# A change to a kernel

A Trainium2 kernel in Tile. Each change is traced through the code before it is run; then its result is given, and at the end why.

## The inputs

From the reference program:

~~~python
D_MODEL = 1024
BATCH = 1
SEQ = 512
DEPTH = 2
GRID_W = 64
CTX_LEN = 256
N_MIXERS = 2
N_MLA = (DEPTH + 1) // 2
N_HYENA = DEPTH // 2
MLA_HEADS = 16
QK_NOPE = 64
QK_ROPE = 32
QK_DIM = QK_NOPE + QK_ROPE
V_HEAD = 64
Q_LORA = 512
KV_LORA = 256
ROPE_THETA = 10000.0
Q_BLOCK = 128
HY_BANDS = 16
HY_POS_DIM = 1 + 2 * HY_BANDS
HY_FILTER_HIDDEN = 64
HY_DECAY_SLOW = math.log(100.0) / 1.5
HY_DECAY_FAST = math.log(100.0) / 0.3
HY_FILTER_INIT = 0.02
D_FF = 2816
EPS = 1e-6
F32 = jnp.float32
DEPTH_2 = 1
SSM_WIDTH = D_MODEL // 2
SSM_GROUP_SIZE = 16
SSM_GROUPS = SSM_WIDTH // SSM_GROUP_SIZE
SSM_STATE = 64
DT_MIN = 1e-3
DT_MAX = 1e-1
POOL_WIDTH = D_MODEL // 2
POOL_WINDOWS = (2, 4, 8, 16)
POOL_GROUPS = len(POOL_WINDOWS)
POOL_GROUP = POOL_WIDTH // POOL_GROUPS
N_IN = 2 * SSM_WIDTH + 2 * POOL_WIDTH + 2 * D_MODEL
_drawn_inputs = setup_inputs
def setup_inputs(seed=0):
    out = dict(first_inputs(seed))
    for name, value in second_inputs(seed + 1).items():
        if name != "x":
            out[name + "_2"] = value
    return out
def setup_inputs(seed=0):
    import zlib
    import numpy as np
    out = dict(_drawn_inputs(seed))
    spreads = {}
    factors = {'mla_g_q': 8.0,
     'hy_b_out': 8.0,
     'ffn_conv_b': 2.734,
     'b_in_2': 7.982,
     'ssm_log_dt_2': 45.384,
     'ssm_lam_re_2': 64.0,
     'ssm_lam_im_2': 38.432,
     'ssm_b_re_2': 54.736,
     'ssm_b_im_2': 58.968,
     'ssm_c_re_2': 56.36,
     'ssm_c_im_2': 55.88,
     'ssm_b_glu_2': 54.767}
    for name, (base, spread) in spreads.items():
        noise = np.random.default_rng([zlib.crc32(name.encode()), seed]).standard_normal(out[name].shape)
        drawn = base * np.exp(spread * noise) if base else spread * noise
        out[name] = jnp.asarray(drawn.astype(out[name].dtype))
    for name, factor in factors.items():
        out[name] = (out[name] * factor).astype(out[name].dtype)
    return out
~~~

## The kernel

This version passes the check below. Parts that the changes do not touch are left out, as marked.

~~~python
import math
from contextlib import ExitStack
import numpy as np
import concourse.bass as bass
import concourse.tile as tile
from concourse import mybir
F32 = mybir.dt.float32
F32R = mybir.dt.float32r
AF = mybir.ActivationFunctionType
ALU = mybir.AluOpType
AX = mybir.AxisListType
PSUM = bass.MemoryType.PSUM
DRAM = bass.MemoryType.DRAM
D = 1024
L = 512
LC = 256
KT = 8
# ... lines 18 to 21 left out
QK_SCALE = 1.0 / math.sqrt(96)
# ... lines 23 to 33 left out
for _n, _w in [
    ("nmix", 16), ("nffn", 16), ("gq", 4), ("gkv", 2), ("hbin", 24), ("hcw", 72), ("hcb", 24),
    ("hbout", 8), ("fcw", 264), ("fcb", 88), ("fing", 8), ("ng2", 8), ("bin2", 32), ("ssmd", 4),
    ("bglu", 4), ("pscale", 4), ("fng2", 8), ("modb", 96),
# ... lines 38 to 40 left out
NVEC = _off
def _cols(v):
    return np.asarray(v).reshape(-1, 128).T
def host_inputs(inp):
    f = lambda n: np.asarray(inp[n])
    out = {}
    out["xT"] = f("x")[0].T.reshape(8, 128, 512)
    out["ctxT"] = f("ctx")[0].T.reshape(8, 128, 256)
    out["c2"] = np.stack([_cols(f("c")[0]), _cols(f("c_ctx"))], axis=2).reshape(128, 16)
    out["crow"] = f("c").reshape(1, 1024)
    vecs = {
        "nmix": _cols(f("norm_mix_g")), "nffn": _cols(f("norm_ffn_g")), "gq": _cols(f("mla_g_q")),
        "gkv": _cols(f("mla_g_kv")), "hbin": _cols(f("hy_b_in")), "hcw": _cols(f("hy_conv_w")),
# ... lines 54 to 56 left out
        "pscale": _cols(f("pool_scale_2")), "fng2": _cols(f("final_norm_g_2")), "modb": _cols(f("mod_b")),
    }
    out["vecs"] = np.concatenate([vecs[n] for n in VEC], axis=1)
    def blocks(w, kt):
        k, n = w.shape
        nm = n // 128
        a = w.reshape(kt, 128, nm, 128).transpose(2, 0, 1, 3).reshape(nm * kt, 128, 128)
# ... lines 64 to 70 stand in the diff
    rot = np.concatenate([np.arange(8, 16), np.arange(0, 8), np.arange(24, 32), np.arange(16, 24)])
    pe = wdkv[:, 256:]
    out["wdkv"] = blocks(np.concatenate([wdkv[:, :256], pe[:, rot], pe[:, rot], pe, pe], axis=1), 8)
    wuq = f("mla_w_uq")[0].reshape(512, 16, 96)
    wuq = np.concatenate([wuq, wuq[:, :, 64:][:, :, rot]], axis=2).reshape(512, 2048)
    out["wuq"] = blocks(wuq, 4)
    out["wuk"] = blocks(f("mla_w_uk")[0], 2)
    out["wuv"] = f("mla_w_uv")[0].reshape(2, 128, 4, 256).transpose(2, 1, 0, 3).reshape(4, 128, 512)
# ... lines 79 to 82 left out
    for l in range(2):
        b = blocks(wup[l], 8).reshape(2, 22, 128, 1024).transpose(1, 0, 2, 3)
        up.append(b.reshape(44, 128, 1024))
        for hf in range(2):
            dn.append(blocks(wdn[l][hf * 1408:(hf + 1) * 1408], 11))
# ... lines 88 to 90 left out
    for q, e in enumerate(((), (0,), (1, 2), (3, 4, 5, 6, 7))):
        order += [16 + 2 * q, 8 + 2 * q, 17 + 2 * q, 9 + 2 * q] + list(e)
    out["hyin"] = blocks(f("hy_w_in")[0], 8)[order]
    out["hyout"] = blocks(f("hy_w_out")[0], 8)
    out["fw1"] = f("hy_f_w1")[0]
    out["fw2"] = f("hy_f_w2")[0]
    out["fw3"] = f("hy_f_w3")[0]
    out["fvec"] = np.stack([f("hy_f_b1")[0], f("hy_f_freq1")[0], f("hy_f_b2")[0], f("hy_f_freq2")[0]], axis=1)
    out["decay"] = f("hy_decay")
    out["dbias"] = f("hy_d_bias")
# ... lines 101 to 115 left out
    def hc(a):
# ... lines 117 to 121 left out
def constants():
# ... lines 123 to 134 left out
    qtab = np.concatenate([np.ones((64, L)), cos, sin], axis=0) * QK_SCALE
    ktab = np.concatenate([sin, sin, cos, cos], axis=0)
# ... lines 137 to 142 left out
    out["zT"] = z.T.astype(np.float32)
    out["negt"] = (-t).reshape(128, 4).astype(np.float32)
# ... lines 145 to 149 left out
    fw = np.stack([c, s, -c, -s], axis=0).transpose(3, 0, 2, 1).reshape(128, 4, 4, 128)
    fw = np.concatenate([fw[:, 0], fw[:, 1], fw[:, 2, 2:], fw[:, 3, 2:]], axis=1).reshape(128, 1536)
    iv = (np.stack([c, s], axis=0) / 512.0).transpose(1, 0, 2, 3).reshape(128, 1024)
    out["fwt"] = fw.astype(np.float32)
    out["ivt"] = iv.astype(np.float32)
    out["ident"] = np.eye(128, dtype=np.float32)
# ... lines 156 to 158 left out
    out["rcnt"] = np.concatenate(rc).astype(np.float32).reshape(1, 2048)
    return out
def build(nc, tc, A, dbg=None):
    dbg = dbg or {}
    es = ExitStack()
    pe, act, dve = nc.tensor, nc.scalar, nc.vector
    def dump(name, ap):
        if name in dbg:
            nc.sync.dma_start(out=dbg[name], in_=ap)
    const = es.enter_context(tc.tile_pool(name="const", bufs=1))
    wp = es.enter_context(tc.tile_pool(name="wp", bufs=4))
    dram = es.enter_context(tc.tile_pool(name="dram", bufs=1, space=DRAM))
    vecs = const.tile([128, NVEC], F32, name="vecs")
    ident = const.tile([128, 128], F32, name="ident")
    ones = const.tile([128, 128], F32, name="ones")
    epst = const.tile([128, 1], F32, name="epst")
    mods = const.tile([128, 96], F32, name="mods")
# ... lines 176 to 183 stand in the diff
        o = VEC[name][0] + i
        return vecs[:, o:o + n]
    def low(n):
        return tc.high_priority(offset=-n)
    def opool(es_, name, bufs, **kw):
        if "space" not in kw:
            kw["reuse_waits"] = "tile"
        return es_.enter_context(tc.tile_pool(name=name, bufs=bufs, **kw))
    class Stream:
        def __init__(self, src, name, width=1024, ahead=1):
            self.src, self.name, self.blk, self.w, self.ahead = src, name, {}, width, ahead
        def load(self, b):
            if b in self.blk or b >= self.src.shape[0]:
                return
            w = self.w
            raw = wp.tile([128, w], F32, name=f"r_{self.name}_{b}", tag="raw")
            nc.sync.dma_start(out=raw, in_=self.src[b])
            hi = wp.tile([128, w], F32R, name=f"h_{self.name}_{b}", tag="whi")
            lo = wp.tile([128, w], F32R, name=f"l_{self.name}_{b}", tag="wlo")
            act.activation(hi, raw, AF.Copy)
            dve.tensor_tensor(out=lo, in0=raw, in1=hi.bitcast(F32), op=ALU.subtract)
            self.blk[b] = (hi, lo)
        def block(self, b):
            for i in range(self.ahead + 1):
                self.load(b + i)
            return self.blk[b]
        def unit(self, u):
            hi, lo = self.block(u // 8)
            o = (u % 8) * 128
            return hi[:, o:o + 128], lo[:, o:o + 128]
    def split(dsthi, dstlo, src):
        act.activation(dsthi, src, AF.Copy)
        dve.tensor_tensor(out=dstlo, in0=src, in1=dsthi.bitcast(F32), op=ALU.subtract)
    def mm3(ps, w, a, start, stop):
        pe.matmul(ps, w[0], a[0], start=start, stop=False)
        pe.matmul(ps, w[0], a[1], start=False, stop=False)
        pe.matmul(ps, w[1], a[0], start=False, stop=stop)
    def chunk(ps, ws, u0, acts, sl):
        n = len(acts)
        for k in range(n):
            mm3(ps, ws.unit(u0 + k), (acts[k][0][:, sl], acts[k][1][:, sl]), k == 0, k == n - 1)
    FULL = slice(0, L)
    HALVES = (slice(0, 256), slice(256, 512))
    def lead(pss, ws, u0s, acts):
        n = len(acts)
        for sl in HALVES:
            for k in range(n):
                for ps, u0 in zip(pss, u0s):
                    mm3(ps[:, sl], ws.unit(u0 + k), (acts[k][0][:, sl], acts[k][1][:, sl]), k == 0, k == n - 1)
    def stats(pp, tp, tiles, dim):
        w = tiles[0].shape[-1]
        accs = None
        for k, t in enumerate(tiles):
            sq = tp.tile([128, 256], F32, name=f"sq{k}", tag="sq", bufs=2)[:, :w]
            act.activation(sq, t, AF.Square)
            if accs is None:
                accs = sq
            else:
                a2 = tp.tile([128, 256], F32, name=f"sa{k}", tag="sa", bufs=2)[:, :w]
                dve.tensor_tensor(out=a2, in0=accs, in1=sq, op=ALU.add)
                accs = a2
        ps = pp.tile([128, L], F32, name="ps_st", tag="mm")
        pe.matmul(ps[:, :w], ones, accs, start=True, stop=True)
        sd = tp.tile([128, 256], F32, name="sd", tag="sd", bufs=1)[:, :w]
        act.activation(sd, ps[:, :w], AF.Sqrt, bias=epst, scale=1.0 / dim)
        rs = tp.tile([128, 256], F32, name="rs", tag="rs", bufs=3)[:, :w]
        dve.reciprocal(out=rs, in_=sd)
        return rs
    def affine(tp, t, rs, g, sh, hi, lo):
        w = t.shape[-1]
        y = tp.tile([128, 256], F32, name="ny", tag="ny", bufs=4)[:, :w]
        dve.scalar_tensor_tensor(out=y, in0=t, scalar=g, in1=rs, op0=ALU.mult, op1=ALU.mult)
        if sh is None:
            act.activation(hi, y, AF.Copy)
            dve.tensor_tensor(out=lo, in0=y, in1=hi.bitcast(F32), op=ALU.subtract)
        else:
            act.activation(hi, y, AF.Identity, bias=sh)
            dve.scalar_tensor_tensor(out=lo, in0=y, scalar=sh, in1=hi.bitcast(F32), op0=ALU.add, op1=ALU.subtract)
    def pair_tiles(pool, name, n, w=L, tag=None):
        his = [pool.tile([128, w], F32R, name=f"{name}h{k}", tag=tag or f"{name}h{k}") for k in range(n)]
        los = [pool.tile([128, w], F32R, name=f"{name}l{k}", tag=tag or f"{name}l{k}") for k in range(n)]
        return his, los
    def residual_gemm(pp, ws, acts, evac, u_of=lambda m: m * 8, klead=2, nhalf=2, nxt=None, after=None):
# ... lines 267 to 281 left out
        for i, sl in enumerate(HALVES):
            for m in range(KT - nhalf, KT):
                ps = pp.tile([128, L], F32, name="ps_r", tag="mm")
                chunk(ps[:, :256], ws, u_of(m), acts, sl)
                evac(m, sl, ps[:, :256])
            if after is not None:
                after(sl)
    def M(l, part, k=0, n=8):
        o = l * 48 + part * 8 + k
        return mods[:, o:o + n]
    gM0, gC0, gF0, gM1, gF1, gb1 = [moda[:, 8 * i:8 * i + 8] for i in range(6)]
    shc = moda[:, 48:56]
    def gain(dst, sc, g):
        dve.scalar_tensor_tensor(out=dst, in0=sc, scalar=1.0, in1=g, op0=ALU.add, op1=ALU.mult)
    def mod_row(mpool, cb, n):
        raw = mpool.tile([128, 1024], F32, name="mr", tag="mr", bufs=2)
        nc.sync.dma_start(out=raw, in_=A["modT"][n - 16])
        dve.tensor_tensor_reduce(raw, raw, cb, 1.0, 0.0, ALU.mult, ALU.add, mods[:, n:n + 1])
    def mod_bias(n0, n1):
        dve.tensor_tensor(out=mods[:, n0:n1], in0=mods[:, n0:n1], in1=V("modb", n0, n1 - n0), op=ALU.add)
    def load_cb(mpool):
        cb = mpool.tile([128, 1024], F32, name="cb")
        nc.sync.dma_start(out=cb, in_=A["crow"].broadcast_to([128, 1024]))
        act.activation(cb, cb, AF.Silu)
        return cb
    sc2 = const.tile([128, 16], F32, name="sc2")
    act.activation(sc2, c2, AF.Silu)
    es_a = ExitStack()
    rp = opool(es_a, "rp", 1, side="right")
    tp = opool(es_a, "tp0", 2, side="right")
    x0 = [rp.tile([128, L], F32, name=f"x0_{k}") for k in range(KT)]
    cts = [rp.tile([128, LC], F32, name=f"ct{k}") for k in range(KT)]
    def again(k, name):
        return rp.tile([128, L], F32, name=name, tag=f"x0_{k}")
    def againc(k, name):
# ... lines 317 to 330 stand in the diff
            dve.tensor_scalar(out=n, in0=a, scalar1=1.0 / TWO_PI, scalar2=0.25, op0=ALU.mult, op1=ALU.add)
            dve.tensor_scalar(out=n, in0=n, scalar1=MAGIC, scalar2=None, op0=ALU.add)
        else:
            dve.tensor_scalar(out=n, in0=a, scalar1=1.0 / TWO_PI, scalar2=MAGIC, op0=ALU.mult, op1=ALU.add)
        dve.tensor_scalar(out=n, in0=n, scalar1=MAGIC, scalar2=None, op0=ALU.subtract)
        r = tp.tile(shape, F32, name="rsr" + tag, tag="rsr" + tag, bufs=1)
        dve.scalar_tensor_tensor(out=r, in0=n, scalar=-C1, in1=a, op0=ALU.mult, op1=ALU.add)
        dve.scalar_tensor_tensor(out=r, in0=n, scalar=-C2, in1=r, op0=ALU.mult, op1=ALU.add)
        dve.scalar_tensor_tensor(out=r, in0=n, scalar=-C3, in1=r, op0=ALU.mult, op1=ALU.add)
        if quarter:
            dve.tensor_scalar(out=r, in0=r, scalar1=math.pi / 2, scalar2=None, op0=ALU.add)
        dve.tensor_scalar(out=r, in0=r, scalar1=PI32, scalar2=-PI32, op0=ALU.min, op1=ALU.max)
# ... lines 343 to 349 stand in the diff
            pe.matmul(ps[:64], wgt, src, start=True, stop=True)
            a = tp.tile([64, L], F32, name="fa", bufs=1)
            dve.tensor_scalar(out=a, in0=ps[:64], scalar1=fv[:, 2 * i:2 * i + 1], scalar2=fv[:, 2 * i + 1:2 * i + 2],
                              op0=ALU.add, op1=ALU.mult)
# ... lines 354 to 367 stand in the diff
            pe.matmul(ps[0:1], src[:, 0:1], fw3[:, cs], start=True, stop=True)
            dve.tensor_tensor(out=db[:, cs], in0=ps[0:1], in1=db[:, cs], op=ALU.add)
        w3a = hp.tile([64, 1024], F32, name="w3a")
        dve.tensor_tensor(out=w3a, in0=fw3[:, :1024], in1=fw3[:, 1024:], op=ALU.add)
        dve.tensor_tensor(out=fw3[:, :1024], in0=fw3[:, :1024], in1=fw3[:, 1024:], op=ALU.subtract)
        w3 = (w3a, fw3)
# ... lines 374 to 381 stand in the diff
                w = tp.tile([128, W], F32, name="win", bufs=4)
                act.activation(w, dec, AF.Exp, scale=t["nt"][:, r:r + 1])
                win.append(w)
            for ab in range(2):
                th, tl = [], []
                for r in range(4):
                    ps = pp.tile([128, L], F32, name="psh", tag="mm")
                    pe.matmul(ps[:, :W], src[:, r::4], w3[ab][:, cs], start=True, stop=True)
                    a = tp.tile([128, W], F32, name="ta")
                    dve.tensor_tensor(out=a, in0=ps[:, :W], in1=win[r], op=ALU.mult)
                    if r == 0:
                        dve.tensor_copy(a[0:1, :], db[:, cs])
                    h_ = tp.tile([128, W], F32R, name="tah", bufs=5)
                    l_ = tp.tile([128, W], F32R, name="tal", bufs=5)
# ... lines 396 to 401 stand in the diff
                m = ab
                s = 1 - ab
                for q, (ta, tb), ops in (
                    (0, ([(4 * m, 0), (4 * m + 2, 2)], [(4 * m + 1, 1), (4 * m + 3, 3)]), (ALU.add, ALU.subtract)),
                    (2, ([(4 * m, 0), (8 + 2 * m, 2)], [(4 * s + 1, 1), (9 + 2 * s, 3)]),
                     (ALU.add, ALU.subtract) if ab == 0 else (ALU.subtract, ALU.add)),
                ):
                    ps = pp.tile([128, 2, W], F32, name="pac", tag="mm")
                    acc(ps[:, 0], ta)
                    acc(ps[:, 1], tb)
                    sb = tp.tile([128, W], F32, name="sb")
                    act.activation(sb, ps[:, 1], AF.Copy)
                    for e in range(2):
# ... lines 415 to 526 stand in the diff
    ph.close()
    es_a.close()
    es_o = ExitStack()
    op_ = opool(es_o, "op", 1, side="right")
# ... lines 531 to 536 stand in the diff
    wuv = Stream(A["wuv"], "wuv", width=512, ahead=0)
    vt, Qt, Pt, Tt, Ot = {}, {}, {}, {}, {}
    def proj_v(qr, j):
        uvh, uvl = wuv.block(qr)
        ps = pp.tile([128, L], F32, name="psv", tag="pj")
        js = slice(j * 128, (j + 1) * 128)
        for k in range(2):
            w = slice(k * 256, (k + 1) * 256)
            pe.matmul(ps[:, :256], ckh[k][:, js], uvh[:, w], start=(k == 0), stop=False)
            pe.matmul(ps[:, :256], ckl[k][:, js], uvh[:, w], start=False, stop=False)
            pe.matmul(ps[:, :256], ckh[k][:, js], uvl[:, w], start=False, stop=(k == 1))
        v = ap_.tile([128, 4, 2, 64], F32R, name="v", bufs=12)
        p3 = ps[:, :256].rearrange("p (h d) -> p h d", h=4)
        act.activation(v[:, :, 0, :], p3, AF.Copy)
        dve.tensor_tensor(out=v[:, :, 1, :], in0=p3, in1=v[:, :, 0, :].bitcast(F32), op=ALU.subtract)
        vt[qr, j] = v
    def proj_k(h, part):
        cs = (slice(0, L), KC)[part]
        w_ = cs.stop - cs.start
        psk = pp.tile([128, L], F32, name="psk", tag="pj")
        for k in range(2):
            mm3(psk[:, :w_], wuk.unit(h + k), (ckh[k][:, cs], ckl[k][:, cs]), k == 0, k == 1)
        for e in range(2):
            b = (h + e) % 3
            act.activation(Kh[b][0:64, cs], psk[64 * e:64 * e + 64, :w_], AF.Copy)
            dve.tensor_tensor(out=Kl[b][0:64, cs], in0=psk[64 * e:64 * e + 64, :w_],
                              in1=Kh[b][0:64, cs].bitcast(F32), op=ALU.subtract)
    def proj_q(h):
        psq = pp.tile([128, L], F32, name="psq", tag="pj")
        chunk(psq, wuq, h * 4, cq, FULL)
        qf = ap_.tile([128, L], F32, name="qf", bufs=1)
        dve.tensor_tensor(out=qf, in0=psq, in1=qtab, op=ALU.mult)
        Qh = ap_.tile([128, L], F32R, name="Qh")
        Ql = ap_.tile([128, L], F32R, name="Ql")
        split(Qh, Ql, qf)
        Qt[h] = (Qh, Ql)
    def score(h, i):
        kb = h % 3
        Qh, Ql = Qt[h]
        qs = slice(i * 128, (i + 1) * 128)
        pss = pp.tile([128, 1024], F32, name="pss", tag="sc", bufs=2)
        for ks in (slice(0, L), KC):
# ... lines 579 to 581 left out
        nm = ap_.tile([128, 1], F32, name="nm", bufs=4)
        dve.tensor_reduce(out=nm, in_=pss[:, :NK], axis=AX.X, op=ALU.max, negate=True)
        p = ap_.tile([128, NK], F32, name="p", bufs=8)
        sm = ap_.tile([128, 1], F32, name="sm", bufs=4)
# ... lines 586 to 595 stand in the diff
        for i in range(4):
            pe.transpose(pst[:, i * 128:(i + 1) * 128], Pt[h, i][:, j * 128:(j + 1) * 128], ident)
        pth = ap_.tile([128, L], F32R, name="pth", bufs=4)
        ptl = ap_.tile([128, L], F32R, name="ptl", bufs=4)
        split(pth, ptl, pst)
        Tt[h, j] = (pth, ptl)
    def pv_(h, j):
# ... lines 603 to 606 left out
        pe.matmul(Ot[h], vw, pth, start=(j == 0), stop=False)
        pe.matmul(Ot[h], vw, ptl, start=False, stop=(j == 5))
        if j == 5:
            pso = Ot.pop(h)
# ... lines 611 to 625 stand in the diff
        vq = (h + 2) // 4 if (h % 4 >= 2 and h + 2 < H) else None
        steps = [
            (score, n1, (h + 1, 0)), (proj_q, n2, (h + 2,)), (trans, True, (h, 0)),
            (proj_k, kk, (h + 2, 0)), (trans, True, (h, 1)), (pv_, True, (h, 0)),
            (score, n1, (h + 1, 1)), (trans, True, (h, 2)), (pv_, True, (h, 1)), (trans, True, (h, 3)),
            (proj_v, vq is not None, (vq, 3 * (h % 2))), (pv_, True, (h, 2)),
            (score, n1, (h + 1, 2)), (trans, True, (h, 4)), (pv_, True, (h, 3)),
            (proj_k, kk, (h + 2, 1)), (trans, True, (h, 5)),
# ... lines 634 to 642 stand in the diff
    xp = opool(es, "xp", 1)
    xs = [xp.tile([128, L], F32, name=f"x{k}") for k in range(KT)]
    for k in range(KT):
        nc.sync.dma_start(out=xs[k], in_=A["xT"][k])
    H_ = opool(es, "H", 1)
    tp = opool(es, "tp", 2)
    pp = opool(es, "pp", 6, space=PSUM)
    def tmp(name, dt_=F32, shape=(128, L)):
        return tp.tile(list(shape), dt_, name=name, tag="tmp", bufs=8)
    ph = ExitStack()
    hp = opool(ph, "hpo", 1)
# ... lines 654 to 663 stand in the diff
            dve.scalar_tensor_tensor(out=xs[m][:, sl], in0=ps, scalar=g[:, m:m + 1], in1=xs[m][:, sl],
                                     op0=ALU.mult, op1=ALU.add)
        return ev
    def norm_after(g, sh, his, los):
        def after(sl):
            rs = stats(pp, tp, [t[:, sl] for t in xs], D)
            for k in range(KT):
                affine(tp, xs[k][:, sl], rs, g[:, k:k + 1], sh[:, k:k + 1], his[k][:, sl], los[k][:, sl])
        return after
    up = Stream(A["wup"][0], "up0")
    hh, hl = pair_tiles(H_, "h", KT)
    residual_gemm(pp, Stream(A["wo"], "wo"), list(zip(oh, ol)), resid(M(0, 2)), nxt=up,
                  after=norm_after(gF0, M(0, 3), hh, hl))
    dump("x1", xs[3])
    ph.close()
    es_o.close()
    def conv3(ps, o, w0, w1, w2, b):
        act.activation(o, ps, AF.Identity, scale=w1, bias=b)
        dve.scalar_tensor_tensor(out=o[:, 1:L], in0=ps[:, 0:L - 1], scalar=w0, in1=o[:, 1:L], op0=ALU.mult, op1=ALU.add)
        dve.scalar_tensor_tensor(out=o[:, 0:L - 1], in0=ps[:, 1:L], scalar=w2, in1=o[:, 0:L - 1], op0=ALU.mult, op1=ALU.add)
    def ffn(l, ws, hh, hl, after, nxt, bg):
        ph = ExitStack()
        hp = opool(ph, f"hpf{l}", 1)
        gen = bg(ph)
        hx = list(zip(hh, hl))
        def step(n):
            with low(60):
                for _ in range(n):
                    next(gen, None)
        def fcw(tap, ch):
            return V("fcw", l * 132 + tap * 44 + ch)
        first = [None]
        def pair(p):
            if p == 0:
                psa, psg, first[0] = [pp.tile([128, L], F32, name="psl", tag="mm") for _ in range(3)]
                lead([psa, psg, first[0]], ws, [0, 8, 16], hx)
            else:
                if p == 1:
                    psa = first[0]
                else:
                    psa = pp.tile([128, L], F32, name="psa", tag="mm")
                    chunk(psa, ws, p * 16, hx, FULL)
                psg = pp.tile([128, L], F32, name="psg", tag="mm")
                chunk(psg, ws, p * 16 + 8, hx, FULL)
            oa, og = tmp("oa"), tmp("og")
            for ps, o, ch in ((psa, oa, p), (psg, og, 22 + p)):
                conv3(ps, o, fcw(0, ch), fcw(1, ch), fcw(2, ch), V("fcb", l * 44 + ch))
            act.activation(og, og, AF.Silu)
            dve.tensor_tensor(out=oa, in0=oa, in1=og, op=ALU.mult)
            mh = hp.tile([128, L], F32R, name=f"mh{p}", tag="mh", bufs=12)
# ... lines 714 to 720 stand in the diff
            residual_gemm(pp, wd, ms, resid(M(l, 5)), u_of=lambda m: m * 11, **kw)
        ms = [pair(p) for p in range(12)]
        down(0, ms[:11], nhalf=0)
        ms = ms[11:] + [pair(p) for p in range(12, 22)]
        step(1000)
        down(1, ms, nxt=nxt, after=after)
        ph.close()
# ... lines 728 to 735 stand in the diff
        gain(gF1, M(1, 4), V("nffn", 8, 8))
        dve.tensor_tensor(out=gb1, in0=M(1, 2), in1=V("hbout", 0, 8), op=ALU.mult)
        yield
    hyw = Stream(A["hyin"], "hyin")
    h1, l1 = pair_tiles(H_, "h", KT)
    ffn(0, up, hh, hl, norm_after(gM1, M(1, 0), h1, l1), hyw, bg_mods)
    hh, hl = h1, l1
    dump("mods", mods[:, 16:96])
    dump("x2", xs[3])
    up = Stream(A["wup"][1], "up1")
    def hyena(ws, hh, hl, after, nxt):
        ph = ExitStack()
        hp = opool(ph, "hpy", 1)
        x1t = [hp.tile([128, L], F32, name=f"x1_{i}") for i in range(KT)]
        bi = hp.tile([128, 24], F32, name="bi")
        fx = hp.tile([128, 24, 2], F32, name="fx")
        ph2 = ExitStack()
        hp = opool(ph2, "hpy2", 1)
        ft = wp.tile([128, 1024], F32, name="ft2", tag="raw")
        iv = hp.tile([128, 1024], F32, name="iv")
        nc.sync.dma_start(out=ft, in_=A["fwt"][:, :1024])
        nc.sync.dma_start(out=iv, in_=A["ivt"])
        fth = hp.tile([128, 1024], F32R, name="fth2")
        ftl = hp.tile([128, 1024], F32R, name="ftl2")
        split(fth, ftl, ft)
        hcw = lambda t: V("hcw", t * 24, 24)
        dve.tensor_tensor(out=bi, in0=hcw(0), in1=hcw(1), op=ALU.add)
        dve.tensor_tensor(out=bi, in0=bi, in1=hcw(2), op=ALU.add)
        dve.tensor_tensor(out=bi, in0=bi, in1=V("hbin", 0, 24), op=ALU.mult)
        dve.tensor_tensor(out=bi, in0=bi, in1=V("hcb", 0, 24), op=ALU.add)
        dve.tensor_tensor(out=fx[:, :, 0], in0=hcw(0), in1=V("hbin", 0, 24), op=ALU.mult)
        dve.tensor_tensor(out=fx[:, :, 1], in0=hcw(2), in1=V("hbin", 0, 24), op=ALU.mult)
        hx = list(zip(hh, hl))
# ... lines 769 to 771 left out
        W = 256
# ... lines 773 to 775 left out
        def fft(q, vh, vl):
            t256 = lambda name, tag, bufs=1: hp.tile([128, W], F32, name=name, tag=tag, bufs=bufs)
            hf, cs = q // 2, slice((q % 2) * W, (q % 2) * W + W)
# ... lines 779 to 834 left out
                py = pp.tile([128, 4, 128], F32, name="py", tag="bg", bufs=2)
# ... lines 836 to 848 left out
        for q in range(4):
            vh = hp.tile([128, 4, W], F32R, name="vh", bufs=2)
            vl = hp.tile([128, 4, W], F32R, name="vl", bufs=2)
            for i2 in range(2):
                i = 2 * q + i2
                pv = pp.tile([128, L], F32, name="pv", tag="mm")
# ... lines 855 to 870 left out
                cs = slice(i2 * 128, i2 * 128 + 128)
# ... lines 872 to 876 left out
        hp = opool(ph2, "hpy3", 1)
# ... lines 878 to 888 left out
    hh, hl = h1, l1
# ... lines 890 to 901 left out
    def ssm_prep(ph):
        tp = opool(ph, "tps", 1)
        def big(name, shape=(128, 8, 8, 16)):
# ... lines 905 to 924 left out
        range_sin(tp, un, ang, [128, 16], tag="s")
        range_sin(tp, uc, ang, [128, 16], quarter=True, tag="s")
# ... lines 927 to 935 left out
        dve.reciprocal(out=rd, in_=den)
# ... lines 937 to 996 left out
        for _ in range(3):
# ... lines 998 to 1002 left out
        u0, u1 = [big(n, (128, 16, 32)) for n in ("du0", "du1")]
# ... lines 1004 to 1009 left out
        while n < NJ:
# ... lines 1011 to 1015 left out
            sh = [128, 16, n]
# ... lines 1017 to 1029 left out
    def after2(sl):
        acc = []
        for g in (None, 1):
            a = None
            for k in range(KT):
                sq = tp.tile([128, 256], F32, name=f"sq{k}", tag="sq", bufs=2)
# ... lines 1036 to 1038 left out
                else:
                    a2 = tp.tile([128, 256], F32, name=f"sa{k}", tag="sa", bufs=2)
                    dve.tensor_tensor(out=a2, in0=a, in1=sq, op=ALU.add)
                    a = a2
            ps = pp.tile([128, L], F32, name="ps_st", tag="mm")
# ... lines 1044 to 1050 left out
        rs = []
        for v in (v2, v1):
            act.activation(v, v, AF.Sqrt)
            r = tp.tile([128, 256], F32, name="rs", tag="rs", bufs=3)
# ... lines 1055 to 1064 left out
    ph = ExitStack()
    hp = opool(ph, "hp2", 1)
    hh, hl = h1, l1
    hx = list(zip(hh, hl))
# ... lines 1069 to 1073 left out
        ps = pp.tile([128, L], F32, name="psp", tag="mm")
        chunk(ps, ws, pos_[0], hx, FULL)
        pos_[0] += 8
        act.activation(out, ps, func, bias=V("bin2", m))
    p0 = [pp.tile([128, L], F32, name=f"pl{i}", tag="mm") for i in range(2)]
    lead(p0, ws, [0, 8], hx)
    for m in range(4):
# ... lines 1081 to 1086 left out
        act.activation(ua.rearrange("p s j -> p j s"), ps.rearrange("p (j s) -> p j s", s=T), AF.Identity,
                       bias=V("bin2", m))
# ... lines 1089 to 1178 left out
        ps = pp.tile([128, L], F32, name="psp", tag="mm")
# ... lines 1180 to 1219 left out
        ps = pp.tile([128, L], F32, name="psp", tag="mm")
        chunk(ps, wg, m * 4, list(zip(ygh, ygl)), FULL)
        gt = tmp("gt")
        act.activation(gt, ps, AF.Sigmoid, bias=V("bglu", m))
# ... lines 1224 to 1248 left out
    def after3(sl):
        rs = stats(pp, tp, [t[:, sl] for t in xs], D)
# ... lines 1251 to 1271 left out
~~~

## The check

Each version is built for the chip and then run in the instruction-level simulator with its race detector on. The run must end, and the outputs must be finite and agree with the reference within bounds. A version can fail by a data race, a semaphore race, a deadlock, NaN or inf, wrong values, a read of memory that it has not written, or a refusal by the build. The simulator fills memory that was never written with NaN and refuses most reads of bytes that still belong to an earlier tile. Tile gives a tile its slot at its first write; tiles of one tag take their slots in the order in which the code first writes them, while other ready work may be reordered; a deadlock over slots is found when the kernel is built. The race detector takes semaphore waits and drains, with what follows from them, as order. Queue order serves between TensorE's matmuls and transposes, except in the row-tile case below; on another engine it does not order a compute instruction's write after an earlier compute instruction's read, whatever the distance. It also counts as data races, when nothing orders them, two engines on one PSUM bank and 32-partition quadrant, reads included; two matmuls from different row tiles of one tiling mode into one bank and quadrant; and two Pool instructions in which different Q7 cores both read or both write the same 16 partitions, the cores being counted from each operand's start partition. A wait on an engine's compute instruction covers its earlier compute instructions. Most reads of SBUF or PSUM bytes last written under another tensor's name are refused, padding included.

## Change 1, to the kernel above

~~~diff
--- before.py
+++ after.py
@@ -64,7 +64,7 @@
         a = a.reshape(nm * kt // 8, 8, 128, 128).transpose(0, 2, 1, 3)
         return a.reshape(nm * kt // 8, 128, 1024)
     mw = f("mod_w")
-    out["mod0"] = mw[0][:, :2048].reshape(8, 128, 2, 1024).transpose(0, 2, 1, 3).reshape(16, 128, 1024)
+    out["mod0"] = mw[0][:, :2048].reshape(8, 128, 2, 2, 512).transpose(3, 0, 1, 2, 4).reshape(16, 128, 1024)
     out["modT"] = np.concatenate([mw[0][:, 2048:].T, mw[1].T], axis=0).reshape(80, 128, 1024)
     out["wdq"] = blocks(f("mla_w_dq")[0], 8)
     wdkv = f("mla_w_dkv")[0]
@@ -176,8 +176,6 @@
     moda = const.tile([128, 64], F32, name="moda")
     c2 = const.tile([128, 16], F32, name="c2")
     nc.sync.dma_start(out=c2, in_=A["c2"])
-    nc.sync.dma_start(out=vecs, in_=A["vecs"])
-    nc.sync.dma_start(out=ident, in_=A["ident"])
     nc.gpsimd.memset(ones, 1.0)
     nc.gpsimd.memset(epst, EPS)
     def V(name, i=0, n=1):
@@ -317,14 +315,12 @@
         return rp.tile([128, LC], F32, name=name, tag=f"ct{k}")
     pp = opool(es_a, "pp0", 5, space=PSUM)
     psm = [pp.tile([2, 512], F32, name=f"psm{i}", tag="mm") for i in range(4)]
-    def hyena_inputs(hp):
-        t = {}
-        for n, sh, src in (("zT", [33, L], "zT"), ("fw1", [33, 64], "fw1"), ("fw2", [64, 64], "fw2"),
-                           ("fv", [64, 4], "fvec"), ("nt", [128, 4], "negt"), ("db", [1, 1024], "dbias"),
-                           ("fw3", [64, 2048], "fw3")):
+    def hyena_inputs(hp, t, n1):
+        for n, sh, src in (("zT", [33, L], A["zT"]), ("fw1", [33, 64], A["fw1"]), ("fw2", [64, 64], A["fw2"]),
+                           ("fv", [64, 4], A["fvec"]), ("fw3", [64, 2048], A["fw3"]), ("nt", [128, 4], A["negt"]),
+                           ("db", [1, 1024], A["dbias"]), ("dec", [128, 1024], A["decay"].broadcast_to([128, 1024])))[len(t):n1]:
             t[n] = hp.tile(sh, F32, name=n)
-            nc.sync.dma_start(out=t[n], in_=A[src])
-        return t
+            nc.sync.dma_start(out=t[n], in_=src)
     def range_sin(tp, out, a, shape, quarter=False, tag=""):
         n = tp.tile(shape, F32, name="rsn" + tag, tag="rsn" + tag, bufs=1)
         if quarter:
@@ -343,7 +339,7 @@
         act.activation(out, r, AF.Sin)
     Hd = dram.tile([2, 8, 128, 512], F32, name="Hd")
     def hyena_filter(hp, tp, pp, t):
-        fw3, fv, db = t["fw3"], t["fv"], t["db"]
+        fv = t["fv"]
         src, wgt = t["zT"], t["fw1"]
         for i in range(2):
             ps = pp.tile([128, L], F32, name="psf", tag="mm")
@@ -354,14 +350,9 @@
             g = hp.tile([64, L], F32, name=f"fg{i}")
             range_sin(tp, g, a, [64, L])
             src, wgt = g, t["fw2"]
-        tabs = []
-        for c0, w in ((0, 1024), (1024, 512)):
-            raw = wp.tile([128, w], F32, name="ftr", tag="raw")
-            nc.sync.dma_start(out=raw, in_=A["fwt"][:, c0:c0 + w])
-            hi = wp.tile([128, w], F32R, name="fth", tag="whi")
-            lo = wp.tile([128, w], F32R, name="ftl", tag="wlo")
-            split(hi, lo, raw)
-            tabs += [(hi[:, o:o + 128], lo[:, o:o + 128]) for o in range(0, w, 128)]
+            yield
+        tabs = t["tabs"]
+        fw3, db = t["fw3"], t["db"]
         for hf in range(2):
             cs = slice(hf * 512, hf * 512 + 512)
             ps = pp.tile([128, L], F32, name="psr", tag="mm")
@@ -374,8 +365,7 @@
         W = 256
         for qd in range(4):
             cs = slice(qd * W, qd * W + W)
-            dec = tp.tile([128, W], F32, name="dec", bufs=2)
-            nc.sync.dma_start(out=dec, in_=A["decay"][:, cs].broadcast_to([128, W]))
+            dec = t["dec"][:, cs]
             act.activation(dec, dec, AF.Abs)
             win = []
             for r in range(4):
@@ -396,6 +386,7 @@
                     split(h_, l_, a)
                     th.append(h_)
                     tl.append(l_)
+                yield
                 def acc(ps, terms):
                     for i, (o, r) in enumerate(terms):
                         mm3(ps, tabs[o], (th[r], tl[r]), i == 0, i == len(terms) - 1)
@@ -415,112 +406,176 @@
                         o = tp.tile([128, W], F32, name="ho", bufs=3)
                         dve.tensor_tensor(out=o, in0=ps[:, 0], in1=sb, op=ops[e])
                         nc.sync.dma_start(out=Hd[qd // 2, 2 * (q + e) + ab][:, (qd % 2) * W:(qd % 2) * W + W], in_=o)
+                    yield
     es_f = ExitStack()
     fhp = opool(es_f, "fhp", 1)
     ftp = opool(es_f, "ftp", 2)
     fpp = opool(es_f, "fpp", 3, space=PSUM)
-    fin_ = hyena_inputs(fhp)
-    for n in range(16):
-        raw = wp.tile([128, 1024], F32, name="rmod", tag="raw")
-        nc.sync.dma_start(out=raw, in_=A["mod0"][n])
-        for i in range(2):
-            pe.matmul(psm[2 * (n % 2) + i], sc2[:, 2 * (n // 2):2 * (n // 2) + 2], raw[:, i * 512:(i + 1) * 512],
-                      start=(n < 2), stop=(n >= 14))
-        if n == 9:
-            for k in range(KT):
-                nc.sync.dma_start(out=x0[k], in_=A["xT"][k])
+    fin_ = {}
+    hyena_inputs(fhp, fin_, 4)
+    nc.sync.dma_start(out=vecs, in_=A["vecs"])
+    nc.sync.dma_start(out=ident, in_=A["ident"])
+    filt = hyena_filter(fhp, ftp, fpp, fin_)
+    mraw = {}
+    def mod_load(n0, n1):
+        for n in range(n0, n1):
+            mraw[n] = wp.tile([128, 1024], F32, name="rmod", tag="raw")
+            nc.sync.dma_start(out=mraw[n], in_=A["mod0"][n])
+    def mod_mm(n0, n1):
+        for n in range(n0, n1):
+            k = n % 8
+            for i in range(2):
+                pe.matmul(psm[2 * (n // 8) + i], sc2[:, 2 * k:2 * k + 2], mraw[n][:, i * 512:(i + 1) * 512],
+                          start=(k == 0), stop=(k == 7))
+    scc = const.tile([128, 16], F32, name="scc")
+    def mod_cols(hf):
+        scr = [tp.tile([128, L], F32, name="scr", tag="zf", bufs=3)[0:2] for _ in range(2)]
+        act.activation(scr[0], psm[2 * hf], AF.Copy)
+        dve.tensor_copy(scr[1], psm[2 * hf + 1])
+        pst = pp.tile([128, 16], F32, name="pst0", tag="mm")
+        for n in range(8):
+            pe.transpose(pst[:, 2 * n:2 * n + 2], scr[n // 4][:, (n % 4) * 128:(n % 4 + 1) * 128], ident[0:2, 0:2])
+        pv = pst.rearrange("p (j n s) -> p j s n", j=2, s=2)
+        o = slice(4 * hf, 4 * hf + 4)
+        for s_, g in ((0, gM0), (1, gC0)):
+            d = scc[:, 8 * s_ + 4 * hf:8 * s_ + 4 * hf + 4]
+            dve.tensor_tensor(out=d, in0=pv[:, 1, s_], in1=V("modb", 8 + 4 * hf, 4), op=ALU.add)
+            gain(g[:, o], d, V("nmix", 4 * hf, 4))
+        for s_, dst in ((0, mods[:, o]), (1, shc[:, o])):
+            dve.tensor_tensor(out=dst, in0=pv[:, 0, s_], in1=V("modb", 4 * hf, 4), op=ALU.add)
+    def rstd(tiles, dim):
+        w = tiles[0].shape[-1]
+        acc = None
+        for t in tiles:
+            sq = tp.tile([128, L], F32, name="sqf", tag="sqf", bufs=1)[:, :w]
+            act.activation(sq, t, AF.Square)
+            if acc is not None:
+                a2 = tp.tile([128, L], F32, name="saf", tag="saf")[:, :w]
+                dve.tensor_tensor(out=a2, in0=acc, in1=sq, op=ALU.add)
+                sq = a2
+            acc = sq
+        return rstd_of(acc, dim)
+    def rstd_of(acc, dim):
+        w = acc.shape[-1]
+        ps = pp.tile([128, L], F32, name="ps_st", tag="mm")
+        pe.matmul(ps[:, :w], ones, acc, start=True, stop=True)
+        rs = tp.tile([128, L], F32, name="rsf", tag="rsf", bufs=1)[:, :w]
+        act.activation(rs, ps[:, :w], AF.Sqrt, bias=epst, scale=1.0 / dim)
+        dve.reciprocal(out=rs, in_=rs)
+        return rs
+    def modulate(t, g, sh, hi, lo):
+        z = tp.tile([128, L], F32, name="zf", tag="zf", bufs=3)[:, :t.shape[-1]]
+        act.activation(z, t, AF.Identity, scale=g, bias=sh)
+        split(hi, lo, z)
+    ph = ExitStack()
+    hp = opool(ph, "hp0", 1, side="right")
+    hh, hl = pair_tiles(hp, "h", KT)
+    ch_, cl_ = pair_tiles(hp, "c", KT, LC)
+    hx = list(zip(hh, hl))
+    hc = list(zip(ch_, cl_))
+    ktab = hp.tile([128, L], F32, name="ktab")
+    mod_load(0, 4)
+    next(filt)
+    hyena_inputs(fhp, fin_, 9)
+    fin_["tabs"] = []
+    for c0, w in ((0, 1024), (1024, 512)):
+        raw = wp.tile([128, w], F32, name="ftr", tag="raw")
+        nc.sync.dma_start(out=raw, in_=A["fwt"][:, c0:c0 + w])
+        hi = fhp.tile([128, w], F32R, name=f"fth{c0}")
+        lo = fhp.tile([128, w], F32R, name=f"ftl{c0}")
+        split(hi, lo, raw)
+        fin_["tabs"] += [(hi[:, o:o + 128], lo[:, o:o + 128]) for o in range(0, w, 128)]
+    for k in range(KT):
+        nc.sync.dma_start(out=x0[k], in_=A["xT"][k])
+    mod_mm(0, 4)
+    mod_load(4, 8)
+    next(filt)
+    mod_mm(4, 8)
+    rs = rstd(x0, D)
+    for k in range(KT):
+        dve.tensor_tensor(out=x0[k], in0=x0[k], in1=rs, op=ALU.mult)
+    mod_cols(0)
+    for k in range(4):
+        modulate(x0[k], gM0[:, k:k + 1], M(0, 0, k, 1), hh[k], hl[k])
     for k in range(KT):
         nc.sync.dma_start(out=cts[k], in_=A["ctxT"][k])
-    pst = pp.tile([128, 32], F32, name="pst0", tag="mm")
-    for j in range(2):
-        scr = rp.tile([128, 1024], F32, name="scr", tag="mr", bufs=2)[0:2]
-        for i in range(2):
-            act.activation(scr[:, i * 512:(i + 1) * 512], psm[2 * j + i], AF.Copy)
-        for n in range(8):
-            pe.transpose(pst[:, 16 * j + 2 * n:16 * j + 2 * n + 2], scr[:, n * 128:(n + 1) * 128], ident[0:2, 0:2])
-    pv = pst.rearrange("p (j n s) -> p j s n", j=2, s=2)
-    scc = const.tile([128, 16], F32, name="scc")
-    for s_, dst in ((0, mods[:, 0:8]), (1, shc)):
-        dve.tensor_tensor(out=dst, in0=pv[:, 0, s_], in1=V("modb", 0, 8), op=ALU.add)
-        dve.tensor_tensor(out=scc[:, 8 * s_:8 * s_ + 8], in0=pv[:, 1, s_], in1=V("modb", 8, 8), op=ALU.add)
-    gain(gM0, scc[:, 0:8], V("nmix", 0, 8))
-    gain(gC0, scc[:, 8:16], V("nmix", 0, 8))
-    rsx = [stats(pp, tp, [t[:, sl] for t in x0], D) for sl in HALVES]
-    rsc = stats(pp, tp, cts, D)
-    with low(1200):
-        hyena_filter(fhp, ftp, fpp, fin_)
+    nc.sync.dma_start(out=ktab, in_=A["ropet"][:, L:])
+    for n in range(8, 16):
+        mod_load(n, n + 1)
+        next(filt)
+        mod_mm(n, n + 1)
+        if n == 11:
+            rs = rstd(cts, D)
+            for k in range(KT):
+                dve.tensor_tensor(out=cts[k], in0=cts[k], in1=rs, op=ALU.mult)
+    wdkv = Stream(A["wdkv"], "wdkv")
+    for b in range(3):
+        wdkv.load(b)
+    mod_cols(1)
+    for k in range(4, 8):
+        modulate(x0[k], gM0[:, k:k + 1], M(0, 0, k, 1), hh[k], hl[k])
+    dump("hx", hh[3].bitcast(F32))
+    for k in range(KT):
+        modulate(cts[k], gC0[:, k:k + 1], shc[:, k:k + 1], ch_[k], cl_[k])
+    psx = [pp.tile([128, L], F32, name="psx", tag="mm") for _ in range(3)]
+    for k in range(KT):
+        for m in range(3):
+            mm3(psx[m], wdkv.unit(m * 8 + k), hx[k], k == 0, k == 7)
+        next(filt, None)
+    for _ in filt:
+        pass
     es_f.close()
     es_mla = ExitStack()
     mp = opool(es_mla, "mp", 1)
-    ph = ExitStack()
-    hp = opool(ph, "hp0", 1, side="right")
     qtab = mp.tile([128, L], F32, name="qtab")
-    ktab = hp.tile([128, L], F32, name="ktab")
     nc.sync.dma_start(out=qtab, in_=A["ropet"][:, :L])
-    nc.sync.dma_start(out=ktab, in_=A["ropet"][:, L:])
-    hh, hl = pair_tiles(hp, "h", KT)
-    ch_, cl_ = pair_tiles(hp, "c", KT, LC)
-    for sl, rs in zip(HALVES, rsx):
-        for k in range(KT):
-            affine(tp, x0[k][:, sl], rs, gM0[:, k:k + 1], M(0, 0, k, 1), hh[k][:, sl], hl[k][:, sl])
-    for k in range(KT):
-        affine(tp, cts[k], rsc, gC0[:, k:k + 1], shc[:, k:k + 1], ch_[k], cl_[k])
-    hx = list(zip(hh, hl))
-    hc = list(zip(ch_, cl_))
-    dump("hx", hh[3].bitcast(F32))
-    wdq = Stream(A["wdq"], "wdq")
-    cqf = [again(i, f"cqf{i}") for i in range(4)]
-    pl = [pp.tile([128, L], F32, name="psq", tag="mm") for _ in range(2)]
-    lead(pl, wdq, [0, 8], hx)
-    for m in range(4):
-        if m < 2:
-            ps = pl[m]
-        else:
-            ps = pp.tile([128, L], F32, name="psq", tag="mm")
-            chunk(ps, wdq, m * 8, hx, FULL)
-        act.activation(cqf[m], ps, AF.Copy)
-    with low(1500):
-        cb = load_cb(rp)
-        for i in range(16, 32):
-            mod_row(rp, cb, i)
-        mod_bias(16, 32)
-    wdkv = Stream(A["wdkv"], "wdkv")
     NK = L + LC
-    ckvf = [(again(4 + i, f"ckx{i}"), againc(i, f"ckc{i}")) for i in range(2)]
+    ckvf = [(again(i, f"ckx{i}"), againc(i, f"ckc{i}")) for i in range(2)]
     Kh = [mp.tile([128, NK], F32R, name=f"Kh{i}") for i in range(3)]
     Kl = [mp.tile([128, NK], F32R, name=f"Kl{i}") for i in range(3)]
     ckh, ckl = pair_tiles(mp, "ck", 2, NK)
     cqh, cql = pair_tiles(mp, "cq", 4)
     KC = slice(L, NK)
+    wdq = Stream(A["wdq"], "wdq")
     for m in range(3):
-        psx = pp.tile([128, L], F32, name="psx", tag="mm")
-        chunk(psx, wdkv, m * 8, hx, FULL)
         psc = pp.tile([128, L], F32, name="psc", tag="mm")
         chunk(psc[:, :LC], wdkv, m * 8, hc, slice(0, LC))
-        if m == 0:
-            for sl in HALVES:
-                rs = stats(pp, tp, [t[:, sl] for t in cqf], 512)
-                for k in range(4):
-                    affine(tp, cqf[k][:, sl], rs, V("gq", k), None, cqh[k][:, sl], cql[k][:, sl])
         if m < 2:
-            act.activation(ckvf[m][0], psx, AF.Copy)
+            act.activation(ckvf[m][0], psx[m], AF.Copy)
             act.activation(ckvf[m][1], psc[:, :LC], AF.Copy)
         else:
-            kpx, kpc = again(6, "kpx"), againc(2, "kpc")
-            u0, u1 = again(7, "u0")[0:64], tp.tile([64, L], F32, name="u1", bufs=1)
-            dve.tensor_tensor(out=u0, in0=psx[0:64, :], in1=ktab[0:64, :], op=ALU.mult)
-            dve.tensor_tensor(out=u1, in0=psx[64:128, :], in1=ktab[64:128, :], op=ALU.mult)
+            kpx, kpc = again(2, "kpx"), againc(2, "kpc")
+            u0, u1 = again(3, "u0")[0:64], again(4, "u1")[0:64]
+            dve.tensor_tensor(out=u0, in0=psx[2][0:64, :], in1=ktab[0:64, :], op=ALU.mult)
+            dve.tensor_tensor(out=u1, in0=psx[2][64:128, :], in1=ktab[64:128, :], op=ALU.mult)
             dve.tensor_tensor(out=kpx[64:128], in0=u0, in1=u1, op=ALU.add)
             act.activation(kpc[64:128], psc[64:128, :LC], AF.Copy)
             for i in range(3):
                 split(Kh[i][64:128, :L], Kl[i][64:128, :L], kpx[64:128])
                 split(Kh[i][64:128, KC], Kl[i][64:128, KC], kpc[64:128])
-        if m == 1:
-            for sl in HALVES + (KC,):
-                src = [ckvf[k][1] if sl is KC else ckvf[k][0][:, sl] for k in range(2)]
-                rs = stats(pp, tp, src, 256)
+    acc = None
+    for m in range(4):
+        ps = pp.tile([128, L], F32, name="psq", tag="mm")
+        chunk(ps, wdq, m * 8, hx, FULL)
+        act.activation(cqh[m], ps, AF.Copy, scale=V("gq", m))
+        dve.scalar_tensor_tensor(out=cql[m], in0=ps, scalar=V("gq", m), in1=cqh[m].bitcast(F32),
+                                 op0=ALU.mult, op1=ALU.subtract)
+        sq = tp.tile([128, L], F32, name="sqf", tag="sqf", bufs=1)
+        act.activation(sq, ps, AF.Square)
+        if m:
+            a2 = tp.tile([128, L], F32, name="saf", tag="saf")
+            dve.tensor_tensor(out=a2, in0=acc, in1=sq, op=ALU.add)
+            sq = a2
+        acc = sq
+        if m == 0:
+            for sl, src in ((slice(0, L), [t[0] for t in ckvf]), (KC, [t[1] for t in ckvf])):
+                rs = rstd(src, 256)
                 for k in range(2):
-                    affine(tp, src[k], rs, V("gkv", k), None, ckh[k][:, sl], ckl[k][:, sl])
+                    y = tp.tile([128, L], F32, name="zf", tag="zf", bufs=3)[:, :src[k].shape[-1]]
+                    dve.scalar_tensor_tensor(out=y, in0=src[k], scalar=V("gkv", k), in1=rs, op0=ALU.mult, op1=ALU.mult)
+                    split(ckh[k][:, sl], ckl[k][:, sl], y)
+    rs = rstd_of(acc, 512)
+    dve.tensor_tensor(out=qtab, in0=qtab, in1=rs, op=ALU.mult)
     cq = list(zip(cqh, cql))
     dump("cq", cqh[1].bitcast(F32))
     dump("ck", ckh[1].bitcast(F32))
@@ -531,6 +586,8 @@
     ph = ExitStack()
     pp = opool(ph, "ppa", 1, space=PSUM)
     ap_ = opool(ph, "ap", 2)
+    rowp = opool(ph, "rowp", 1)
+    cb = load_cb(rowp)
     O = [op_.tile([128, L], F32, name=f"O{k}") for k in range(KT)]
     wuq = Stream(A["wuq"], "wuq")
     wuk = Stream(A["wuk"], "wuk", ahead=0)
@@ -586,10 +643,7 @@
         act.activation(p, pss[:, :NK], AF.Exp, bias=nm, accum_out=sm)
         rsm = ap_.tile([128, 1], F32, name="rsm", bufs=4)
         dve.reciprocal(out=rsm, in_=sm)
-        if i < 3:
-            act.activation(p, p, AF.Copy, scale=rsm)
-        else:
-            dve.tensor_scalar(out=p, in0=p, scalar1=rsm, scalar2=None, op0=ALU.mult)
+        act.activation(p, p, AF.Copy, scale=rsm)
         Pt[h, i] = p
     def trans(h, j):
         pst = pp.tile([128, L], F32, name="pst", tag="tr", bufs=2)
@@ -611,15 +665,19 @@
             ot = ap_.tile([64, L], F32, name="ot", bufs=1)
             act.activation(ot, pso[64:128, :], AF.Copy)
             dve.tensor_tensor(out=O[h // 2][64 * (h % 2):64 * (h % 2) + 64, :], in0=pso[0:64, :], in1=ot, op=ALU.add)
-    proj_q(0)
     proj_k(0, 0)
     proj_k(0, 1)
+    proj_v(0, 0)
+    proj_q(0)
+    proj_v(0, 1)
     proj_q(1)
     for i in range(4):
         score(0, i)
-        proj_v(0, i)
+        if i > 1:
+            proj_v(0, i)
     proj_v(0, 4)
     proj_v(0, 5)
+    nrow = 16
     for h in range(H):
         n1, n2 = h + 1 < H, h + 2 < H
         kk = n2 and h % 2 == 0
@@ -634,9 +692,13 @@
             (proj_v, vq is not None, (vq, 3 * (h % 2) + 1)), (score, n1, (h + 1, 3)), (pv_, True, (h, 4)),
             (proj_v, vq is not None, (vq, 3 * (h % 2) + 2)), (pv_, True, (h, 5)),
         ]
-        for fn, ok, args in steps:
+        for n, (fn, ok, args) in enumerate(steps):
             if ok:
                 fn(*args)
+            if n in (8, 17) and nrow < 40:
+                with low(60):
+                    mod_row(rowp, cb, nrow)
+                nrow += 1
     ph.close()
     es_mla.close()
     dump("O", O[3])
@@ -654,10 +716,7 @@
     oh, ol = pair_tiles(hp, "o", KT)
     for k in range(KT):
         split(oh[k], ol[k], O[k])
-    cb = load_cb(hp)
-    for i in range(32, 48):
-        mod_row(hp, cb, i)
-    mod_bias(32, 48)
+    mod_bias(16, 40)
     gain(gF0, M(0, 4), V("nffn", 0, 8))
     def resid(g):
         def ev(m, sl, ps):
@@ -714,7 +773,7 @@
             ml = hp.tile([128, L], F32R, name=f"ml{p}", tag="ml", bufs=12)
             split(mh, ml, oa)
             if p > 0:
-                step(4)
+                step(4 if p < 14 else 1)
             return mh, ml
         def down(hf, ms, **kw):
             wd = Stream(A["wdn"][l * 2 + hf], f"dn{l}{hf}")
@@ -728,8 +787,10 @@
     def bg_mods(ph):
         mpool = opool(ph, "modb", 1)
         cb = load_cb(mpool)
-        for i in range(48, 96):
+        for i in range(40, 96):
             mod_row(mpool, cb, i)
+            if i == 47:
+                mod_bias(40, 48)
             yield
         mod_bias(48, 96)
         gain(gM1, M(1, 1), V("nmix", 8, 8))
~~~

### Trace

1. The hunks, in order:
   - `mod0` gets a new host layout, 16 blocks of [128,1024].
   - The `vecs` and `ident` DMAs move later.
   - `hyena_inputs` fills a dict in two parts and adds `dec`.
   - `hyena_filter` becomes a generator with its tables in `fhp`.
   - The front part is rewritten. It touches pool `wp` tag `raw`; pool `pp0` tag `mm` (5 banks); pool `tp0` tags `sqf` (bufs=1), `saf`, `rsf` (bufs=1) and `zf` (bufs=3); and tiles `scc`, `hh`, `hl`, `ch_`, `cl_`, `psx`.
   - `wdkv` now precedes `wdq`; the `gq` scale goes in at evacuation and the q rstd goes into `qtab`.
   - Attention gains `rowp` with `cb` and `mr`; all four `p` scalings go to ScalarE; the prologue order changes; 24 `mod_row` calls are interleaved.
   - `mod_bias` ranges become 16-40, 40-48 and 48-96, and the `step` counts change.

2. `mod0`. Source [1024,2048] becomes axes (k,p,j,hf,c) = (8,128,2,2,512). `transpose(3, 0, 1, 2, 4)` gives (hf,k,p,j,c), so block n = 8·hf+k and column = 512·j+c. `mod_mm` uses `k = n % 8`, weights `sc2[:, 2*k:2*k+2]`, bank `psm[2 * (n // 8) + i]` and `raw[:, i*512...]`, so i is j. For n=0, k=0 starts psm[0] and psm[1]; n=7 stops them; n=8 starts psm[2] and psm[3]; n=15 stops them. `mod_cols(hf)` transposes scr[n//4] block n%4 into columns 2n:2n+2, and (j n s) with j=2, s=2 gives n=4. The shift goes to `mods[:, 4hf:4hf+4]` with modb 4hf, the scale takes modb 8+4hf. Both agree with the column meaning before the change.

3. `vecs` and `ident`. Is either read before its DMA is traced? The first printed readers are `mod_cols(0)` and `V("gq", m)`, both after `nc.sync.dma_start(out=vecs, ...)`. The first filter segment reads `fv` and `zT` only. Closed.

4. `hyena_inputs`. The first call slices [0:4] (zT, fw1, fw2, fv). The second has len(t)=4 and slices [4:9] (fw3, nt, db, dec). `tabs` is added afterwards. The generator's first `next` stops at the yield for i=0, the second at i=1, and the third, at n=8, reads `t["tabs"]`, by then filled. `dec` columns are made absolute once per quarter. Closed.

5. `raw` slots, four of them. n=0..3 take all four; `ftr` for 1024 columns is next and needs the slot of block 0, whose reader `mod_mm(0, 4)` is traced later. Is that a cycle? The matmul for n=0 needs `sc2`, block 0 and psm[0], and nothing of `ftr`. It is ready work that may run ahead, so block 0 is released. Then come `ftr` 2, n=4..7, n=8..15 and three `wdkv` blocks, each freeing in turn. No cycle.

6. `whi`/`wlo`. `wdkv` holds three of four slots. Its `load(3)` returns because 384 columns make three blocks. wdq block 0 takes the fourth slot; wdq block 1 waits for wdkv block 0, freed after `psc` m=0, which precedes. No cycle.

7. PSUM. `pp0` 5 banks plus `fpp` 3 make 8. The write order of tag `mm` is psm0, psm1, ps_st, pst, psm2, psm3, ps_st, pst, psx×3, psc. At the psx point psm0 to psm3 are already evacuated by `mod_cols`, so at most 3 psx plus psc are live. Closed.

8. Space where `fhp`, `ftp`, `tp0`, `rp` and `hp0` coexist. const (printed tiles) 4640; wp 49152; rp 24576; tp0 2048+4096+2048+6144 = 14336; hp0 32768+16384+2048 = 51200; fhp 2048+256+256+32+8192+32+4096+4096+4096+4096+12288 = 39488; ftp 2048+2048+2048+4096+2048+5120+5120+2048+3072 = 27648. The sum is 211040. The Trainium skill's SBUF page leaves about 208 KiB (about 212,800 bytes) usable after the descriptor scratch, so this fits by about 1,800 bytes, unless left-out lines add const tiles. Attention phase: 4640+49152+16384 (O)+49152 (mp)+78208 (ap)+12288 (rowp) = 209824, also within. No refusal is shown.

9. `rstd(x0, D)`, by hand:
   - The tile is `sq = tp.tile([128, L], F32, name="sqf", tag="sqf", bufs=1)[:, :w]`, one slot.
   - Trip 0: ScalarE writes sq#0 into the slot. `acc` is None, so no add is issued, and `acc = sq` keeps sq#0.
   - Trip 1: a new tile sq#1 of the same tag is made and `act.activation(sq, t, AF.Square)` is its first write. It needs the only slot, held by sq#0.
   - sq#0 has one reader: `dve.tensor_tensor(out=a2, in0=acc, in1=sq, op=ALU.add)` of trip 1, with acc = sq#0 and in1 = sq#1.
   
   Can sq#0 be released before that add? No, the add is its accessor. Can the add run before sq#1 is written? No, it reads sq#1. So sq#1's write waits for sq#0's release, the release waits for the add, and the add waits for sq#1's write.

10. Does any reordering or other copy break the cycle? All three edges are data or slot edges. `saf` takes the pool's two slots but is not on the cycle. `reuse_waits="tile"` is set by `opool`; whatever its granularity, both tiles cover the same full 2048 bytes, and sq#0 must still be read after sq#1 exists. The removed path used `stats`, whose `sq` tag has `bufs=2`: sq#0 and sq#1 could stand together, and from trip 2 on `acc` was an `sa` tile. With one slot, trips 2 to 7 would be sound (acc is a2 in `saf`), but trip 1 is not.

11. The same pattern recurs in `rstd(cts, D)`, in `rstd(src, 256)` with two tiles, and in the wdq loop: m=0 leaves `acc = sq` in `sqf`, and m=1 writes a new `sqf` tile before `a2` reads both. In that loop the m=0 body even calls `rstd(src, 256)`, which wants `sqf` while `acc` still holds it.

12. Other places, briefly. `scr` holds two of three `zf` slots until the transposes end, and `modulate` waits behind them without a cycle. `rsf` with one slot is read by the x0 multiplies before the next one. `act.activation(cqh[m], ps, AF.Copy, scale=V("gq", m))` scales per partition, and `cql` is the matching remainder. The q rstd varies along the free dimension and is the same on every partition, so folding it into `qtab` commutes with the projection. `nrow` runs 16 to 39 over 12 heads, two per head, matching `mod_bias(16, 40)`; rows 40 to 47 get their bias at i=47, before `resid(M(l, 5))` reads them in `down`, since step calls of pairs 1 to 11 cover 44 rows.

13. Weighing. Layout, table and space checks close. The single-slot `sqf` cycle in the first `rstd` call lies on every schedule and is met while slots are assigned during the build, before any simulated run. The forecast is a deadlock over the `sqf` slot, at the second square of `rstd(x0, D)`.

Verdict before the run: it deadlocks (chance of passing: 3 in 100).

### Result

The version deadlocked.

~~~text
DeadlockException: Deadlock detected!
Tile sqf_251 (needed by I-252, InstActivation from kernel.py::451) is waiting for a slot of tag 'sqf' (without tag= or offset=, a tile's tag is its name) of pool 'tp0' (bufs=1); all of that tag's slots are held by sqf_249.
Tile rmod_521 (needed by I-522, InstDMACopy from kernel.py::423) is waiting for a slot of tag 'raw' of pool 'wp' (bufs=4); all of that tag's slots are held by rmod_336, rmod_391, rmod_416, rmod_441.
If the tiles on a line above must be live at the same time, raise bufs= for their tag or give some of them another tag.
  line 1328, in kernel: with tile.TileContext(nc) as tc:
~~~

## Trying a fix

Step 9 found this: sqf_251 is its sq#1, sqf_249 its sq#0, in the one slot of tag 'sqf', pool 'tp0'. The rmod_521 line follows: by step 7's order psm[2] waits behind ps_st. Step 11's copies need mending too; another 2048-byte slot exceeds step 8's margin.

~~~diff
--- before.py
+++ after.py
@@ -448,11 +448,11 @@
         acc = None
         for t in tiles:
-            sq = tp.tile([128, L], F32, name="sqf", tag="sqf", bufs=1)[:, :w]
-            act.activation(sq, t, AF.Square)
-            if acc is not None:
-                a2 = tp.tile([128, L], F32, name="saf", tag="saf")[:, :w]
-                dve.tensor_tensor(out=a2, in0=acc, in1=sq, op=ALU.add)
-                sq = a2
-            acc = sq
+            if acc is None:
+                acc = tp.tile([128, L], F32, name="saf", tag="saf")[:, :w]
+                act.activation(acc, t, AF.Square)
+            else:
+                sq = tp.tile([128, L], F32, name="sqf", tag="sqf", bufs=1)[:, :w]
+                act.activation(sq, t, AF.Square)
+                dve.tensor_tensor(out=acc, in0=acc, in1=sq, op=ALU.add)
         return rstd_of(acc, dim)
     def rstd_of(acc, dim):
@@ -561,11 +561,11 @@
         dve.scalar_tensor_tensor(out=cql[m], in0=ps, scalar=V("gq", m), in1=cqh[m].bitcast(F32),
                                  op0=ALU.mult, op1=ALU.subtract)
-        sq = tp.tile([128, L], F32, name="sqf", tag="sqf", bufs=1)
-        act.activation(sq, ps, AF.Square)
-        if m:
-            a2 = tp.tile([128, L], F32, name="saf", tag="saf")
-            dve.tensor_tensor(out=a2, in0=acc, in1=sq, op=ALU.add)
-            sq = a2
-        acc = sq
+        if m == 0:
+            acc = tp.tile([128, L], F32, name="saf", tag="saf")
+            act.activation(acc, ps, AF.Square)
+        else:
+            sq = tp.tile([128, L], F32, name="sqf", tag="sqf", bufs=1)
+            act.activation(sq, ps, AF.Square)
+            dve.tensor_tensor(out=acc, in0=acc, in1=sq, op=ALU.add)
         if m == 0:
             for sl, src in ((slice(0, L), [t[0] for t in ckvf]), (KC, [t[1] for t in ckvf])):
~~~

Each sum now keeps one saf tile and adds into it in place, so an sqf tile has no later square among its readers. In the wdq loop the outer sum and the nested rstd sum fill the two saf slots, and the second nested call takes the slot that the first frees. tp0 keeps its size. The risk is a hidden fault: the narrow space total of step 8, or a later slot wait. Chance of passing: 77 in 100.

The patched version passed the check.

The run confirms that the deadlock is gone and that nothing behind it fails the check; the patched version was not run on a chip. The patch cures the fault and gives up no part of the change: `sqf` keeps one slot, and the adds were a chain already. The repeats were mended in the same try, so neither edit is proven alone. The forecast's "no later square among its readers" held in the failing version too, where the reader was an add; what changed is that no add reads two `sqf` tiles.

## Why change 1 failed

The rule comes from the code and the message: two tiles of one tag that one instruction reads need two slots at once, so a tag with `bufs=1` cannot supply both. Before the change `stats` was protected by `bufs=2` on `sq`. The patched lines keep the running sum in `saf`, so each add reads only one `sqf` tile.

On a chip. The build stops while the instructions are being ordered, so no program exists and nothing reaches a chip.

The trace in hindsight. The trace's forecast was right, and step 9 decided it. Step 11's repeats, in `rstd(cts, D)`, `rstd(src, 256)` and the `wdq` loop, were not reached as faults of their own in the failing version; the patched version removes all of them. Step 5's finding of no cycle in `raw` is borne out: the patched version keeps those loads and builds. Step 8's margin rested on left-out lines for further const tiles; the patched version keeps the same slots in `tp0`, and it builds. Step 3 is wrong that the first filter segment reads `fv` and `zT` only: its matmul also reads `fw1`. The first `hyena_inputs` call loads `fw1`, so the step's finding stands.

To carry over. A running sum that keeps its first term in the tag of the next term needs two slots at its first add, and more if a nested call needs two tiles of that tag live together in between.
